# A change to a kernel

A Trainium2 kernel in Tile. Each change is traced through the code before it is run; then its result is given, and at the end why.

## The inputs

From the reference program:

~~~python
D_MODEL = 1024
BATCH = 1
SEQ = 1024
DEPTH = 1
MIX_WIDTH = D_MODEL
MLA_WIDTH = MIX_WIDTH // 2
RET_WIDTH = MIX_WIDTH - MLA_WIDTH
MLA_HEADS = 4
MLA_NOPE_DIM = 128
MLA_ROPE_DIM = 64
MLA_QK_DIM = MLA_NOPE_DIM + MLA_ROPE_DIM
MLA_V_DIM = MLA_WIDTH // MLA_HEADS
MLA_Q_RANK = 256
MLA_KV_RANK = 128
Q_BLOCK = 128
RET_HEADS = 4
RET_HEAD_DIM = RET_WIDTH // RET_HEADS
RET_CHUNK = 128
MEM_TOKENS = 256
CROSS_HEADS = 4
CROSS_HEAD_DIM = D_MODEL // CROSS_HEADS
N_GROUPS = 4
EXPERTS_PER_GROUP = 8
N_EXPERTS = N_GROUPS * EXPERTS_PER_GROUP
TOP_K = 2
EXPERT_FF = 256
ROPE_BASE = 10000.0
EPS = 1e-6
NEG_INF = -1e30
IN_SPLITS = (MLA_Q_RANK, MLA_KV_RANK, MLA_ROPE_DIM, RET_WIDTH, RET_WIDTH, RET_WIDTH, RET_WIDTH)
IN_COLS = sum(IN_SPLITS)
kernel_name = 'hybrid_mla_retention_hmoe_block'
~~~

The reference program's inputs, by name, type and shape:

~~~text
x: float32 [1, 1024, 1024]
mem: float32 [1, 256, 1024]
positions: int32 [1, 1024]
attn_norm_g: float32 [1, 1024]
w_in: float32 [1, 1024, 2496]
mla_q_norm_g: float32 [1, 256]
mla_w_uq: float32 [1, 256, 768]
mla_kv_norm_g: float32 [1, 128]
mla_w_ukv: float32 [1, 128, 1024]
mla_q_qk_g: float32 [1, 192]
mla_k_qk_g: float32 [1, 192]
ret_gn_g: float32 [1, 512]
w_out: float32 [1, 1024, 1024]
cross_norm_g: float32 [1, 1024]
mem_norm_g: float32 [1, 1024]
cross_w_q: float32 [1, 1024, 1024]
cross_w_kv: float32 [1, 1024, 2048]
cross_q_qk_g: float32 [1, 256]
cross_k_qk_g: float32 [1, 256]
cross_w_o: float32 [1, 1024, 1024]
moe_norm_g: float32 [1, 1024]
router_w_group: float32 [1, 1024, 4]
router_b_group: float32 [1, 4]
router_w_expert: float32 [1, 1024, 32]
router_b_expert: float32 [1, 32]
expert_w_gate: float32 [1, 32, 1024, 256]
expert_w_up: float32 [1, 32, 1024, 256]
expert_w_down: float32 [1, 32, 256, 1024]
~~~

## The kernel

This version passes the check below. Parts that the changes do not touch are left out, as marked.

~~~python
import math
from contextlib import ExitStack
import numpy as np
import concourse.bass as bass
import concourse.tile as tile
from concourse import mybir
from concourse._compat import with_exitstack
import concourse._compat as _compat
def _quiet(msg, *args, **kwargs):
    pass
_compat.warn_once_per_call_stack = _quiet
_compat.log.warn_once_per_call_stack = _quiet
# ... lines 13 to 21 left out
OP = mybir.AluOpType
AX = mybir.AxisListType
PSUM = bass.MemoryType.PSUM
DRAM = bass.MemoryType.DRAM
S = 1024
D = 1024
NT = 8
EPS = 1e-6
NE = 32
FF = 256
CAP = 128
OUT_ROWS = S + 128
# ... lines 34 to 43 stand in the diff
C1 = 6.28125
# ... lines 45 to 48 left out
def shape_constants():
    lg = np.log(1.0 - 2.0 ** (-5.0 - np.arange(NH)))
    t = np.arange(S, dtype=np.float64) + 1.0
# ... lines 52 to 62 left out
    c["slot"][:, 128] = S + j
# ... lines 64 to 66 left out
    f = np.float32(10000.0) ** (-np.arange(half, dtype=np.float32) / np.float32(half))
# ... lines 68 to 70 left out
_CONST_NAMES = ["ident", "tri", "neg", "dec", "freq", "tok", "slot", "pick"]
# ... lines 72 to 88 stand in the diff
        mm(out, sH, mL, start=False, stop=False)
        mm(out, sL, mH, start=False, stop=stop)
    def split(self, H, L, src, scale=None):
        nc = self.nc
        if scale is None:
            nc.scalar.activation(H, src, AF.Copy)
            nc.vector.tensor_tensor(L, src, H.bitcast(F32), OP.subtract)
        else:
            nc.scalar.activation(H, src, AF.Copy, scale=scale)
# ... lines 98 to 105 left out
    def wpiece(self, srcs, n, gains, name):
        raw = self.wtile().rearrange("p (k n) -> p k n", k=2)
        H = self.W.tile([128, 2, 512], F32R, name="wh", tag="wh", bufs=WB)
        L = self.W.tile([128, 2, 512], F32R, name="wl", tag="wl", bufs=WB)
# ... lines 110 to 133 left out
    def constants(self):
        nc, a, sm = self.nc, self.a, self.sm
        self.ident = sm.tile([128, 128], F32, name="ident", bufs=1)
        nc.sync.dma_start(self.ident, a["c_ident"])
        self.mhalf = sm.tile([128, 1], F32, name="mhalf", bufs=1)
        nc.gpsimd.memset(self.mhalf, -0.5)
        warm = sm.tile([128, 1], F32, name="warm", bufs=1)
        nc.gpsimd.tensor_tensor(warm, self.mhalf, self.mhalf, OP.mult)
        nc.gpsimd.tensor_tensor(warm, warm, self.mhalf, OP.pow)
        self.gain = {}
        self.load_gain("attn_norm_g", 8)
    def late_constants(self):
# ... lines 146 to 152 stand in the diff
        self.identb = sm.tile([128, 128], BF, name="identb", bufs=1)
        nc.vector.tensor_copy(self.identb, self.ident)
        self.dec = sm.tile([128, NT, 2, NH], F32, name="dec", bufs=1)
# ... lines 156 to 163 left out
    def pos_tables(self):
        nc, a, sm = self.nc, self.a, self.sm
        pi = sm.tile([128, NT], I32, name="posi", bufs=1)
        nc.sync.dma_start(pi, a["positions"][0].rearrange("(t p) -> p t", p=128))
        pf = sm.tile([128, NT], F32, name="posf", bufs=1)
# ... lines 169 to 186 stand in the diff
            nc.vector.scalar_tensor_tensor(fl(red), fl(n), -C3, fl(red), OP.mult, OP.add)
# ... lines 188 to 194 stand in the diff
    def mla_tables(self):
        nc, sm = self.nc, self.sm
        self.rt = {}
        gg = []
        for name in ("mla_q_qk_g", "mla_k_qk_g"):
            g = self.a[name][0]
            gb = self.small([128, 64], "gb")
            nc.sync.dma_start(gb, g[128:192].partition_broadcast(128))
# ... lines 203 to 210 stand in the diff
                nc.vector.tensor_tensor(Sn[:, :, s], self.sin[s][:, :, ::2], bc(1 - s), OP.mult)
# ... lines 212 to 234 stand in the diff
            self.nc.scalar.activation(t[:, :m * 128], tr[:, :m * 128], AF.Copy)
        return [t[:, i * 128:(i + 1) * 128] for i in range(m)]
    def square(self, acc, src, scale=1.0):
        n = 1
        for k in src.shape[1:]:
# ... lines 240 to 242 left out
        self.nc.scalar.activation(j, src, AF.Square, accum_out=acc, scale=scale)
# ... lines 244 to 247 left out
    def wtile(self, name="raw"):
        return self.W.tile([128, 1024], F32, name=name, tag="raw", bufs=3)
    def phase_a(self):
        nc, a, sm = self.nc, self.a, self.sm
        x = a["x"][0]
        self.ss1 = sm.tile([128, NT], F32, name="ss1", bufs=1)
        self.ssx = sm.tile([128, NT, 2], F32, name="ssx", bufs=1)
        self.r1 = sm.tile([128, NT], F32, name="r1", bufs=1)
        self.xT = []
        w_in = a["w_in"][0]
        wc = None
        for tb in range(NT):
            xt = self.wtile("xin")
# ... lines 261 to 267 stand in the diff
                t0 = {1: 0, 3: 2, 7: 4}[tb]
                nc.vector.tensor_tensor(self.ss1[:, t0:tb + 1], self.ssx[:, t0:tb + 1, 0], self.ssx[:, t0:tb + 1, 1],
                                        OP.add)
                self.inv_rms(self.r1[:, t0:tb + 1], self.ss1[:, t0:tb + 1], D, "r1")
# ... lines 272 to 280 stand in the diff
            nc.sync.dma_start(self.cd[tb * 128:(tb + 1) * 128, :], c)
            if "c" in self.dbg:
                nc.sync.dma_start(self.dbg["c"][tb * 128:(tb + 1) * 128, :], c)
    def phase_b(self):
        nc, a, sm = self.nc, self.a, self.sm
# ... lines 286 to 288 left out
        vs = sm.tile([128, NT, NH], F32, name="vs", bufs=1)
        nc.vector.tensor_tensor(vs, self.dec[:, :, 0, :], r2[:, :, None].to_broadcast([128, NT, NH]), OP.mult)
        os = sm.tile([128, NT, NH], F32, name="os", bufs=1)
        nc.vector.tensor_tensor(os, self.dec[:, :, 1, :], self.r1[:, :, None].to_broadcast([128, NT, NH]), OP.mult)
        rh = sm.tile([128, NT], F32, name="rh", bufs=1)
        nc.vector.tensor_scalar(rh, self.r1, 0.5, None, OP.mult)
# ... lines 295 to 313 stand in the diff
                t1 = wk[:, :256].rearrange("p (q s c) -> p q s c", q=2, s=2)
                nc.vector.tensor_tensor(t1, y, self.cos[:, tb, None, None, :].to_broadcast([128, 2, 2, 64]), OP.mult)
                qk = wk[:, 256:].rearrange("p (q s c) -> p q s c", q=2, s=2)
                for s in range(2):
                    nc.vector.tensor_tensor(qk[:, :, s], y[:, :, 1 - s],
# ... lines 319 to 329 stand in the diff
                o = sc[:, 128:256]
# ... lines 331 to 333 left out
                if tb < NT - 1:
                    nc.tensor.matmul(state[:, :128], qkf[:, 128:], v, start=(tb == 0), stop=(tb == NT - 2),
                                     skip_group_check=True)
                    ssb = self.small([128, 128], "ssb")
                    nc.scalar.activation(ssb, state[:, :128], AF.Copy)
# ... lines 339 to 357 left out
    def rope_mla(self, out, y, tb, name, heads):
        nc = self.nc
        C, Sn = self.rt[name]
# ... lines 361 to 366 left out
    def phase_c(self):
        nc, a, sm = self.nc, self.a, self.sm
# ... lines 369 to 372 left out
        wukv = self.wpiece([wkv[:, i * 512:(i + 1) * 512] for i in range(2)], 512, [gkv, gkv], "ukv")
# ... lines 374 to 394 stand in the diff
                    self.square(st[:, 4 + 2 * i + h:5 + 2 * i + h], p[:, h, 0])
                nc.scalar.activation(vn[:, 2 * i:2 * i + 2], p[:, :, 1], AF.Copy)
                pk.append(p)
            V.append(vn)
# ... lines 399 to 405 stand in the diff
                    self.square(st[:, 2 * i + h:2 * i + h + 1], p[:, h])
                q = self.slot([128, 3, 128], name="qn")
# ... lines 408 to 417 stand in the diff
            self.inv_rms(f, st, 192, "f8")
            fq = self.small([128, 4], "fq")
            nc.vector.tensor_scalar(fq, f[:, :4], 192 ** -0.5, None, OP.mult)
            kn = self.slot([128, NH, 128], name="kn")
            for i in range(2):
                nc.vector.tensor_tensor(kn[:, 2 * i:2 * i + 2], pk[i][:, :, 0],
                                        f[:, 4 + 2 * i:6 + 2 * i, None].to_broadcast([128, 2, 128]), OP.mult)
            krt = self.slot([128, 512], name="krt")
            kr1 = krt[:, 256:320].rearrange("p (h s c) -> p h s c", h=1, s=2)
            self.rope_mla(kr1, c[:, None, 384:448].rearrange("p h (s c) -> p h s c", s=2), tb, "mla_k_qk_g", 1)
# ... lines 428 to 443 stand in the diff
                rows = slice(64 * hh, 64 * hh + 64)
# ... lines 445 to 451 stand in the diff
                             g < ng - 1)
                    if g == ng - 1:
                        nc.tensor.matmul(s[:, k1 - k0 - 128:k1 - k0], self.identb, self.negb, start=False, stop=True)
                    nc.vector.tensor_reduce(mx[:, g:g + 1], sn, axis=AX.X, op=OP.max)
                    sc.append((sn, k0, k1))
# ... lines 457 to 459 left out
                nc.vector.scalar_tensor_tensor(nb, mx[:, 0:1], -1.0, fq[:, h:h + 1], OP.mult, OP.mult)
# ... lines 461 to 467 stand in the diff
                if ng == 2:
# ... lines 469 to 471 left out
                PT = []
# ... lines 473 to 479 stand in the diff
            oa = self.slot([128, NH, 128], name="oa")
            nc.scalar.activation(oa, po.rearrange("p (h c) -> p h c", h=NH), AF.Copy)
            for dst in [self.mad] + ([self.dbg["mixa"]] if "mixa" in self.dbg else []):
                nc.sync.dma_start(dst.rearrange("(h v) t -> v h t", h=NH)[:, :, tk], oa)
    def phase_d(self):
        nc, a, sm = self.nc, self.a, self.sm
        x = a["x"][0]
        go = sm.tile([128, 8], F32, name="go", bufs=1)
        nc.vector.memset(go[:, :4], 1.0)
        nc.sync.dma_start(go[:, 4:8], a["ret_gn_g"][0].rearrange("(k p) -> p k", p=128))
        self.sx1 = sm.tile([128, NT, 2], F32, name="sx1", bufs=1)
        w = a["w_out"][0]
        oT = [None] * NT
        self.x1T = [[] for _ in range(NT)]
        for c in range(2):
            cols = slice(c * 512, (c + 1) * 512)
            wc = self.wchunk(lambda k: w[k * 128:(k + 1) * 128, cols], 512, go)
            for tb in range(NT):
                rows = slice(tb * 128, (tb + 1) * 128)
                if c == 0:
                    ma = self.slot([128, NH, 128], name="ma")
# ... lines 501 to 516 stand in the diff
        t = self.small([128, NT], "t8")
        nc.vector.tensor_tensor(t, self.sx1[:, :, 0], self.sx1[:, :, 1], OP.add)
        self.inv_rms(self.rx1, t, D, "rx1")
    def phase_e0(self):
        nc, a, sm = self.nc, self.a, self.sm
# ... lines 522 to 528 left out
        mT = []
        for m in range(2):
            mt = self.wtile("mem")
            nc.sync.dma_start(mt, a["mem"][0][m * 128:(m + 1) * 128, :])
            sq = self.small([128, 4], "sqm")
            for i in range(2):
                self.square(sq[:, i:i + 1], mt[:, i * 512:(i + 1) * 512])
# ... lines 536 to 552 stand in the diff
                ph = p.rearrange("p (h c) -> p h c", h=2)
                st = self.small([128, 2], "stk")
                for h in range(2):
                    self.square(st[:, h:h + 1], ph[:, h])
                f = self.small([128, 2], "fk")
# ... lines 558 to 564 stand in the diff
                    ms = slice(m * 128, (m + 1) * 128)
                    self.split(self.cK[h][0][:, d, ms], self.cK[h][1][:, d, ms], tr[:, i * 128:(i + 1) * 128],
                               ggc[:, d:d + 1])
    def phase_e(self):
        nc, a, sm = self.nc, self.a, self.sm
        w = a["cross_w_q"][0]
        for c in range(2):
# ... lines 572 to 578 stand in the diff
                st = self.small([128, 2], "stq")
                for h in range(2):
                    self.square(st[:, h:h + 1], q[:, h * 256:(h + 1) * 256])
# ... lines 582 to 589 stand in the diff
                        self.mm3(s[:, h * 256:(h + 1) * 256], qT[2 * h + d][0], qT[2 * h + d][1], K[0][:, d], K[1][:, d],
                                 d == 0, d == 1)
                mx = self.small([128, 2], "cmx")
                nc.vector.tensor_reduce(mx, s.rearrange("p (h c) -> p h c", h=2), axis=AX.X, op=OP.max)
# ... lines 594 to 596 left out
                P = self.slot([128, 512], name="cP")
                for h in range(2):
                    hs = slice(h * 256, (h + 1) * 256)
                    nc.scalar.activation(P[:, hs], s[:, hs], AF.Exp, bias=nb[:, h:h + 1], scale=f[:, h:h + 1],
                                         accum_out=su[:, h:h + 1])
                rc = self.small([128, 2], "crc")
                nc.vector.reciprocal(rc, su)
# ... lines 604 to 611 stand in the diff
                    for m in range(2):
                        nc.tensor.matmul(po[:, i * 128:(i + 1) * 128], self.cV[m][c][:, vs], PT[2 * h + m],
                                         start=(m == 0), stop=(m == 1))
                oc = self.slot([128, 512], name="oc")
                nc.scalar.activation(oc, po, AF.Copy)
                for dst in [self.ocd] + ([self.dbg["oc"]] if "oc" in self.dbg else []):
                    nc.sync.dma_start(dst[c * 512:(c + 1) * 512, tb * 128:(tb + 1) * 128].rearrange(
                        "(k p) t -> p k t", p=128), oc.rearrange("p (k t) -> p k t", k=4))
    def phase_f(self):
        nc, a, sm = self.nc, self.a, self.sm
# ... lines 622 to 628 left out
        oT = [None] * NT
        x2 = [None] * NT
        s2 = sm.tile([128, NT, 3], F32, name="s2", bufs=1)
        r2 = sm.tile([128, NT], F32, name="rx2", bufs=1)
        for c in range(2):
            cols = slice(c * 512, (c + 1) * 512)
            wc = self.wchunk(lambda k: w[k * 128:(k + 1) * 128, cols], 512, None)
            for tb in range(NT):
                rows = slice(tb * 128, (tb + 1) * 128)
# ... lines 638 to 651 stand in the diff
                if c == 0:
                    continue
                nc.sync.dma_start(self.out[rows, :], x2[tb])
                if "x2" in self.dbg:
# ... lines 656 to 662 stand in the diff
                                                   r2[:, tb:tb + 1], gb.rearrange("t (p k) -> t k p", k=8)[:, ks],
# ... lines 664 to 674 stand in the diff
                                         stop=(i + k == 4))
                nc.vector.tensor_copy(self.logits[:, tb], pl[:, :36])
        self.dump("logits", self.logits.rearrange("p t n -> p (t n)"))
    def route(self):
        nc, a, M = self.nc, self.a, self.M
        t = lambda n, name: M.tile([128, NT, n], F32, name=name, tag="g_" + name, bufs=1)
        bc = lambda ap, n: ap[:, None, :].to_broadcast([128, NT, n])
        col = lambda ap, n: ap.to_broadcast([128, NT, n])
# ... lines 683 to 690 left out
        slot = M.tile([128, 129], F32, name="slot", bufs=1)
# ... lines 692 to 742 left out
        for i in range(2):
            V.tensor_tensor(pw[i], pw[i], one, OP.mult)
            ohe = B[i][:, :, 2].rearrange("p t (g e) -> p t g e", g=4)
            V.tensor_tensor(ohe, ohg[:, :, :, None].to_broadcast([128, NT, 4, 8]),
                            oh[i][:, :, None, :].to_broadcast([128, NT, 4, 8]), OP.mult)
            V.tensor_tensor(B[i][:, :, 0], B[i][:, :, 2], tok[:, :, None].to_broadcast([128, NT, NE]), OP.mult)
            V.tensor_tensor(B[i][:, :, 1], B[i][:, :, 2], col(pw[i], NE), OP.mult)
        self.dump("B0", B[0].rearrange("p t s e -> p (t s e)"))
        self.dump("B1", B[1].rearrange("p t s e -> p (t s e)"))
        ind = M.tile([128, NT, NE], BF, name="ind", bufs=1)
        V.tensor_tensor(ind, B[0][:, :, 2], B[1][:, :, 2], OP.add)
        trib = M.tile([128, 128], BF, name="trib", bufs=1)
# ... lines 755 to 766 stand in the diff
        V.tensor_reduce(cnt, pc[:, :NE], axis=AX.X, op=OP.max)
# ... lines 768 to 771 left out
        wr = t(NE, "wr")
        place = [M.tile([128, NT], F32, name="place%d" % i, bufs=1) for i in range(2)]
        for i in range(2):
            V.tensor_tensor(wr, pr.rearrange("p (t e) -> p t e", t=NT), B[i][:, :, 2], OP.mult)
            V.tensor_reduce(place[i], wr, axis=AX.X, op=OP.add)
# ... lines 777 to 779 left out
        if "idx" in self.dbg:
            f = M.tile([128, NE], F32, name="idxf", bufs=1)
            V.tensor_copy(f, self.idx)
# ... lines 783 to 789 stand in the diff
                nc.vector.tensor_scalar(A, self.slotrow, self.place[i][:, t:t + 1], None, OP.is_equal)
                nc.tensor.matmul(pl, A, self.B[i][:, t].rearrange("p s e -> p (s e)"), start=(t + i == 0),
                                 stop=(t + i == NT))
        gate = M.tile([128, NE], F32, name="gate", tag="gate", bufs=2)
        nc.vector.tensor_copy(gate, pl[:, NE:2 * NE])
        ix = M.tile([128, NE], F32, name="ixf", tag="ixf", bufs=2)
        nc.vector.tensor_scalar(ix, pl[:, 2 * NE:], -1.0, 1.0, OP.mult, OP.add)
        idx = M.tile([128, NE], I32, name="idx", tag="idx", bufs=2)
        nc.vector.scalar_tensor_tensor(idx, ix, self.slotcol, pl[:, :NE], OP.mult, OP.add)
        return idx, gate
    def overflow(self):
        tc, nc, a, M = self.tc, self.nc, self.a, self.M
        wg, wu, wd = a["expert_w_gate"][0], a["expert_w_up"][0], a["expert_w_down"][0]
        n = nc.values_load(self.nch[0:1, 0:1], min_val=1, max_val=NCHUNK)
        with tc.For_i(1, n):
# ... lines 805 to 809 left out
            with tc.For_i(0, NE) as e:
# ... lines 811 to 815 left out
                nc.gpsimd.indirect_dma_start(out=xg[:CAP], out_offset=None, in_=self.hmd,
                                             in_offset=bass.IndirectOffsetOnAxis(ap=ic[:CAP, :1], axis=0),
                                             bounds_check=S - 1, oob_is_err=False)
                raw = [M.tile([128, 8 * FF], F32, name="raw", tag="raw", bufs=RAWB) for _ in range(3)]
                nc.sync.dma_start(raw[0], wg[bass.ds(e, 1)].rearrange("o (p k) n -> p (o k n)", k=8))
                nc.sync.dma_start(raw[1], wu[bass.ds(e, 1)].rearrange("o (p k) n -> p (o k n)", k=8))
# ... lines 822 to 843 stand in the diff
                    nc.scalar.activation(y[:, i * 512:(i + 1) * 512], py, AF.Copy)
                nc.gpsimd.indirect_dma_start(out=self.out, out_offset=bass.IndirectOffsetOnAxis(ap=ic[:CAP, :1], axis=0),
                                             in_=y[:CAP], in_offset=None, compute_op=OP.add)
    def expert_act(self, p, gate):
        nc, M = self.nc, self.M
# ... lines 849 to 851 left out
        pj = lambda ap: ap.rearrange("t (p j) -> t j p", j=2)
        nc.vector.scalar_tensor_tensor(act, pj(sl), gate, pj(p[:, FF:]), OP.mult, OP.mult)
        return act.rearrange("t j p -> t (j p)")
    def moe(self):
        nc, a, M = self.nc, self.a, self.M
# ... lines 857 to 864 left out
        for e in range(NE):
# ... lines 866 to 869 left out
            raw = [M.tile([128, 8 * FF], F32, name="raw", tag="raw", bufs=RAWB) for _ in range(3)]
# ... lines 871 to 873 left out
            W = []
            for j in range(4):
                H = M.tile([128, 2, 2, FF], F32R, name="H", tag="H", bufs=HB)
                L = M.tile([128, 2, 2, FF], F32R, name="L", tag="L", bufs=HB)
                for i in range(2):
                    self.split(H[:, :, i], L[:, :, i],
                               raw[i].rearrange("p (k n) -> p k n", k=8)[:, 2 * j:2 * j + 2])
                W += [(H[:, k].rearrange("p s n -> p (s n)"), L[:, k].rearrange("p s n -> p (s n)")) for k in range(2)]
            Wd = []
            for j in range(2):
                H = M.tile([128, D], F32R, name="H", tag="H", bufs=HB)
                L = M.tile([128, D], F32R, name="L", tag="L", bufs=HB)
                self.split(H, L, raw[2][:, j * D:(j + 1) * D])
# ... lines 887 to 902 stand in the diff
            self.split(aH, aL, tr[:, :FF])
# ... lines 904 to 910 stand in the diff
# ... lines 911 to 913 left out
    def run(self):
        tc = self.tc
# ... lines 916 to 922 stand in the diff
            self.cd = dr.tile([S, 448], F32, name="cd")
            self.mrd = dr.tile([S, 512], F32, name="mrd")
            self.mad = dr.tile([512, S], F32, name="mad")
# ... lines 926 to 953 stand in the diff
# ... lines 954 to 976 left out
~~~

## The check

Each version is built for the chip and then run in the instruction-level simulator with its race detector on. The run must end, and the outputs must be finite and agree with the reference within bounds. A version can fail by a data race, a semaphore race, a deadlock, NaN or inf, wrong values, a read of memory that it has not written, or a refusal by the build. The simulator fills memory that was never written with NaN and refuses most reads of bytes that still belong to an earlier tile. Tile gives a tile its slot at its first write; tiles of one tag take their slots in the order in which the code first writes them, while other ready work may be reordered; a deadlock over slots is found when the kernel is built. The race detector takes semaphore waits and drains, with what follows from them, as order. Queue order serves between TensorE's matmuls and transposes, except in the row-tile case below; on another engine it does not order a compute instruction's write after an earlier compute instruction's read, whatever the distance. It also counts as data races, when nothing orders them, two engines on one PSUM bank and 32-partition quadrant, reads included; two matmuls from different row tiles of one tiling mode into one bank and quadrant; and two Pool instructions in which different Q7 cores both read or both write the same 16 partitions, the cores being counted from each operand's start partition. A wait on an engine's compute instruction covers its earlier compute instructions. Most reads of SBUF or PSUM bytes last written under another tensor's name are refused, padding included.

## Change 1, to the kernel above

~~~diff
--- before.py
+++ after.py
@@ -34,10 +34,6 @@
 NCHUNK = -(-S // CAP)
 NH = 4
 WB = 4
-TS = 42
-MMB = 5
-SMB = 1
-TRB = 2
 RAWB = 8
 HB = 8
 TWO_PI = 2.0 * math.pi
@@ -72,17 +68,17 @@
 class Layer:
     def __init__(self, tc, a, out, dbg=None, stop=None):
         self.tc, self.nc, self.a, self.out, self.dbg, self.stop = tc, tc.nc, a, out, dbg or {}, stop
-    def slot(self, shape, dtype=F32, name="t"):
-        return self.T.tile(shape, dtype, name=name, tag="T")
+    def slot(self, shape, dtype=F32, name="t", bufs=2):
+        return self.P.tile(shape, dtype, name=name, tag=name, bufs=bufs)
     def small(self, shape, name, dtype=F32, bufs=2):
         return self.sm.tile(shape, dtype, name=name, tag=name, bufs=bufs)
-    def mmbank(self, n=512, name="mm"):
-        t = self.ps.tile([128, 512], F32, name=name, tag="mm", bufs=MMB)
+    def bank(self, role, n=512):
+        t = self.ps.tile([128, 512], F32, name="ps_" + role, tag=role, bufs=self.banks[role])
         return t[:, :n]
-    def trbank(self, name="tr"):
-        return self.ps.tile([128, 512], F32, name=name, tag="tr", bufs=TRB)
-    def smbank(self, name="smp"):
-        return self.ps.tile([128, 512], F32, name=name, tag="sm", bufs=SMB)
+    def psum(self, **banks):
+        assert sum(banks.values()) <= 8
+        self.banks = banks
+        return self.tc.tile_pool(name="ps_" + "_".join(banks), bufs=1, space=PSUM, reuse_waits="tile")
     def mm3(self, out, sH, sL, mH, mL, start, stop):
         mm = self.nc.tensor.matmul
         mm(out, sH, mH, start=start, stop=False)
@@ -146,7 +142,7 @@
         nc, a, sm = self.nc, self.a, self.sm
         self.tri = sm.tile([128, 128], F32, name="tri", bufs=1)
         nc.sync.dma_start(self.tri, a["c_tri"])
-        negf = self.slot([128, 128], name="negf")
+        negf = self.slot([128, 128], name="negf", bufs=1)
         nc.sync.dma_start(negf, a["c_neg"])
         self.negb = sm.tile([128, 128], BF, name="negb", bufs=1)
         nc.vector.tensor_copy(self.negb, negf)
@@ -169,18 +165,18 @@
         nc.vector.tensor_copy(pf, pi)
         fr = sm.tile([128, 64], F32, name="freq", bufs=1)
         nc.sync.dma_start(fr, a["c_freq"])
-        ang = self.slot([128, NT, 64], name="ang")
+        ang = self.slot([128, NT, 64], name="ang", bufs=1)
         for t in range(NT):
             nc.vector.tensor_scalar(ang[:, t], fr, pf[:, t:t + 1], None, OP.mult)
-        self.cos = self.slot([128, NT, 64], name="cos")
-        sn = self.slot([128, NT, 64], name="sn")
+        self.cos = self.slot([128, NT, 64], name="cos", bufs=1)
+        sn = self.slot([128, NT, 64], name="sn", bufs=1)
         for dst, sh in ((self.cos, math.pi / 2), (sn, 0.0)):
-            n = self.slot([128, NT, 64], name="n")
+            n = self.slot([128, NT, 64], name="n", bufs=1)
             nc.vector.tensor_scalar(n, ang, 1.0 / TWO_PI, MAGIC + sh / TWO_PI if sh == 0.0 else 0.25, OP.mult, OP.add)
             if sh:
                 nc.vector.tensor_scalar(n, n, MAGIC, None, OP.add)
             nc.vector.tensor_scalar(n, n, MAGIC, None, OP.subtract)
-            red = self.slot([128, NT, 64], name="red")
+            red = self.slot([128, NT, 64], name="red", bufs=1)
             fl = lambda x: x.rearrange("p t c -> p (t c)")
             nc.vector.scalar_tensor_tensor(fl(red), fl(n), -C1, fl(ang), OP.mult, OP.add)
             nc.vector.scalar_tensor_tensor(fl(red), fl(n), -C2, fl(red), OP.mult, OP.add)
@@ -188,7 +184,7 @@
             nc.vector.tensor_scalar(red, red, sh, PI_IN, OP.add, OP.min)
             nc.vector.tensor_scalar(red, red, -PI_IN, None, OP.max)
             nc.scalar.activation(dst, red, AF.Sin)
-        ms = self.slot([128, NT, 64], name="ms")
+        ms = self.slot([128, NT, 64], name="ms", bufs=1)
         nc.vector.tensor_scalar(ms, sn, -1.0, None, OP.mult)
         self.sin = [ms, sn]
         self.mla_tables()
@@ -203,8 +199,8 @@
             gn = self.small([128, 1], "gn")
             nc.sync.dma_start(gn, g[0:128][:, None])
             gg.append(gn)
-            C = self.slot([128, NT, 2, 32], name="C" + name)
-            Sn = self.slot([128, NT, 2, 32], name="S" + name)
+            C = self.tab.tile([128, NT, 2, 32], F32, name="C" + name, bufs=1)
+            Sn = self.tab.tile([128, NT, 2, 32], F32, name="S" + name, bufs=1)
             for s in range(2):
                 bc = lambda i: gb[:, None, i * 32:(i + 1) * 32].to_broadcast([128, NT, 32])
                 nc.vector.tensor_tensor(C[:, :, s], self.cos[:, :, ::2], bc(s), OP.mult)
@@ -212,23 +208,23 @@
             self.rt[name] = (C, Sn)
         self.ggn = sm.tile([128, 1], F32, name="ggn", bufs=1)
         nc.vector.tensor_tensor(self.ggn, gg[0], gg[1], OP.mult)
-    def split_T(self, src, m, pool):
-        H = pool.tile([128, 512], F32R, name="TH", tag="T")
-        L = pool.tile([128, 512], F32R, name="TL", tag="T")
+    def split_T(self, src, m, name, bufs):
+        H = self.slot([128, 512], F32R, name + "H", bufs)
+        L = self.slot([128, 512], F32R, name + "L", bufs)
         self.split(H[:, :m * 128], L[:, :m * 128], src)
         return [(H[:, i * 128:(i + 1) * 128], L[:, i * 128:(i + 1) * 128]) for i in range(m)]
-    def to_T(self, src, nblk, pool):
+    def to_T(self, src, nblk, name, bufs, role="tr"):
         xt = []
         for b in range(0, nblk, 4):
             m = min(4, nblk - b)
-            tr = self.trbank()
+            tr = self.bank(role)
             self.transposes(tr, src[:, b * 128:(b + m) * 128], m)
-            xt += self.split_T(tr[:, :m * 128], m, pool)
+            xt += self.split_T(tr[:, :m * 128], m, name, bufs)
         return xt
-    def to_T1(self, src, m, vector=False):
-        tr = self.trbank()
+    def to_T1(self, src, m, name, bufs, vector=False, role="tr"):
+        tr = self.bank(role)
         self.transposes(tr, src, m)
-        t = self.slot([128, 512], name="TF")
+        t = self.slot([128, 512], F32, name, bufs)
         if vector:
             self.nc.vector.tensor_copy(t[:, :m * 128], tr[:, :m * 128])
         else:
@@ -261,7 +257,7 @@
             nc.sync.dma_start(xt, x[tb * 128:(tb + 1) * 128, :])
             for i in range(2):
                 self.square(self.ssx[:, tb, i:i + 1], xt[:, i * 512:(i + 1) * 512])
-            self.xT.append(self.to_T(xt, 8, self.X))
+            self.xT.append(self.to_T(xt, 8, "xT", 2 * NT))
             if tb == 0:
                 wc = self.wchunk(lambda k: w_in[k * 128:(k + 1) * 128, 0:448], 448, self.gain["attn_norm_g"])
             if tb in (1, 3, 7):
@@ -272,9 +268,9 @@
         self.late_constants()
         self.css = sm.tile([128, NT, 4], F32, name="css", bufs=1)
         for tb in range(NT):
-            p = self.mmbank(448)
+            p = self.bank("pj", 448)
             self.project(p, self.xT[tb], wc)
-            c = self.slot([128, 448], name="c")
+            c = self.slot([128, 448], name="c", bufs=3)
             nc.scalar.activation(c, p, AF.Copy, scale=self.r1[:, tb:tb + 1])
             for i, (o, n) in enumerate(((0, 256), (256, 128), (384, 64))):
                 self.square(self.css[:, tb, i:i + 1], c[:, o:o + n])
@@ -295,19 +291,19 @@
         for h in range(NH):
             wc = self.wchunk(lambda k: w_in[k * 128:(k + 1) * 128, 448:2496].rearrange(
                 "p (g c) -> p g c", g=4)[:, :, h * 128:(h + 1) * 128], 512, self.gain["attn_norm_g"])
-            state = self.ps.tile([128, 512], F32, name="state", tag="sm", bufs=SMB)
+            state = self.bank("st")
             mv = self.small([128, NT, 2], "mv")
-            sg = [self.slot([128, 4, 128], name="sg") for _ in range(2)]
-            mixr = [self.slot([128, 4, 128], name="mixr") for _ in range(2)]
+            sg = [self.slot([128, 4, 128], name="sg", bufs=4) for _ in range(2)]
+            mixr = [self.slot([128, 4, 128], name="mixr", bufs=4) for _ in range(2)]
             ssb = None
             for tb in range(NT):
-                p = self.mmbank()
+                p = self.bank("pj")
                 self.project(p, self.xT[tb], wc)
                 tg = self.small([128, 128], "tg")
                 nc.scalar.activation(tg, p[:, 384:512], AF.Tanh, scale=rh[:, tb:tb + 1])
                 nc.vector.scalar_tensor_tensor(sg[tb // 4][:, tb % 4], tg, 1.0, p[:, 384:512], OP.add, OP.mult)
-                wk = self.slot([128, 512], name="wk")
-                w2 = self.slot([128, 512], name="w2")
+                wk = self.slot([128, 512], name="wk", bufs=3)
+                w2 = self.slot([128, 512], name="w2", bufs=3)
                 v = w2[:, 256:384]
                 nc.scalar.activation(v, p[:, 256:384], AF.Copy, scale=vs[:, tb, h:h + 1])
                 y = p[:, :256].rearrange("p (q s c) -> p q s c", q=2, s=2)
@@ -319,11 +315,11 @@
                                             self.sin[s][:, tb, None, :].to_broadcast([128, 2, 64]), OP.mult)
                 qkf = wk[:, 256:]
                 nc.vector.tensor_tensor(qkf, qkf, wk[:, :256], OP.add)
-                tr = self.trbank()
+                tr = self.bank("tr")
                 self.transposes(tr, qkf, 2)
                 qkT = w2[:, :256]
                 nc.scalar.activation(qkT, tr[:, :256], AF.Copy)
-                sc = self.trbank()
+                sc = self.bank("sc")
                 nc.tensor.matmul(sc[:, :128], qkT[:, 128:], qkT[:, :128], start=True, stop=True)
                 sT = w2[:, 384:]
                 nc.vector.tensor_tensor(sT, sc[:, :128], self.tri, OP.mult)
@@ -374,21 +370,21 @@
         cs = sm.tile([128, NT, 2], F32, name="cs", bufs=1)
         for i, n in enumerate((256, 128)):
             self.inv_rms(cs[:, :, i], self.css[:, :, i], n, "cs")
-        KN = [self.X.tile([128, NH, S], F32R, name="KN%d" % i, tag="KN%d" % i, bufs=1) for i in range(2)]
-        KR = [self.X.tile([128, 2, S], F32R, name="KR%d" % i, tag="KR%d" % i, bufs=1) for i in range(2)]
+        KN = [self.slot([128, NH, S], F32R, "KN%d" % i, 1) for i in range(2)]
+        KR = [self.slot([128, 2, S], F32R, "KR%d" % i, 1) for i in range(2)]
         V = []
         for tb in range(NT):
             tk = slice(tb * 128, (tb + 1) * 128)
-            c = self.slot([128, 448], name="c")
+            c = self.slot([128, 448], name="c", bufs=3)
             nc.sync.dma_start(c, self.cd[tk, :])
             nc.vector.tensor_scalar(c[:, :256], c[:, :256], cs[:, tb, 0:1], None, OP.mult)
             nc.vector.tensor_scalar(c[:, 256:384], c[:, 256:384], cs[:, tb, 1:2], None, OP.mult)
-            cT = self.to_T(c, 3, self.T)
+            cT = self.to_T(c, 3, "cT", 2, "trp")
             st = self.small([128, 8], "st8")
             pk = []
-            vn = self.X.tile([128, NH, 128], F32, name="vn", tag="T")
+            vn = self.slot([128, NH, 128], F32, "vn", NT)
             for i in range(2):
-                p = self.mmbank()
+                p = self.bank("pj")
                 self.mm3(p, cT[2][0], cT[2][1], wukv[i][0], wukv[i][1], True, True)
                 p = p.rearrange("p (h s c) -> p h s c", h=2, s=2)
                 for h in range(2):
@@ -399,7 +395,7 @@
             nc.vector.tensor_tensor(st[:, 4:8], st[:, 4:8], self.css[:, tb, 2:3].to_broadcast([128, 4]), OP.add)
             qT = []
             for i in range(2):
-                p = self.mmbank(384)
+                p = self.bank("pj", 384)
                 self.project(p, cT[:2], wuq[i])
                 p = p.rearrange("p (h c) -> p h c", h=2)
                 for h in range(2):
@@ -408,10 +404,10 @@
                 nc.scalar.activation(q[:, :2], p[:, :, :128], AF.Copy)
                 self.rope_mla(q[:, 2].rearrange("p (h s c) -> p h s c", h=2, s=2),
                               p[:, :, 128:].rearrange("p h (s c) -> p h s c", s=2), tb, "mla_q_qk_g", 2)
-                tr = self.trbank()
+                tr = self.bank("trp")
                 self.transposes(tr, q.rearrange("p k c -> p (k c)"), 3)
-                H = self.slot([128, 3, 128], F32R, name="qTH")
-                L = self.slot([128, 3, 128], F32R, name="qTL")
+                H = self.slot([128, 3, 128], F32R, name="qTH", bufs=4)
+                L = self.slot([128, 3, 128], F32R, name="qTL", bufs=4)
                 self.split(H, L, tr[:, :384].rearrange("p (k c) -> p k c", k=3))
                 qT.append((H, L))
             f = self.small([128, 8], "f8")
@@ -428,16 +424,16 @@
             kr = krt[:, :256].rearrange("p (h c) -> p h c", h=NH)
             nc.vector.tensor_tensor(kr, kr1.rearrange("p h s c -> p h (s c)").to_broadcast([128, NH, 64]),
                                     f[:, 4:8, None].to_broadcast([128, NH, 64]), OP.mult)
-            tr = self.trbank()
+            tr = self.bank("trp")
             self.transposes(tr, kn.rearrange("p k c -> p (k c)"), 4)
             self.split(KN[0][:, :, tk], KN[1][:, :, tk], tr.rearrange("p (k c) -> p k c", k=4), self.ggn)
-            tr = self.trbank()
+            tr = self.bank("trp")
             self.transposes(tr, kr.rearrange("p k c -> p (k c)"), 2)
             self.split(KR[0][:, :, tk], KR[1][:, :, tk], tr[:, :256].rearrange("p (k c) -> p k c", k=2))
             nk = tb + 1
             groups = {5: [(0, 384), (384, 640)]}.get(nk) or [(k, min(k + 512, nk * 128)) for k in range(0, nk * 128, 512)]
             ng = len(groups)
-            po = self.smbank("po")
+            po = self.bank("po")
             for h in range(NH):
                 i, hh = divmod(h, 2)
                 qH, qL = qT[i]
@@ -445,7 +441,7 @@
                 mx = self.small([128, 4], "mx")
                 sc = []
                 for g, (k0, k1) in enumerate(groups):
-                    s = self.mmbank()
+                    s = self.bank("sc")
                     sn = s[:, :k1 - k0]
                     self.mm3(sn, qH[:, hh], qL[:, hh], KN[0][:, h, k0:k1], KN[1][:, h, k0:k1], True, False)
                     self.mm3(sn, qH[rows, 2], qL[rows, 2], KR[0][rows, i, k0:k1], KR[1][rows, i, k0:k1], False,
@@ -461,7 +457,7 @@
                 su = self.small([128, 2], "su")
                 P = []
                 for g, (sn, k0, k1) in enumerate(sc):
-                    pt = self.slot([128, 512], name="P")
+                    pt = self.slot([128, 512], name="P", bufs=6)
                     nc.scalar.activation(pt[:, :k1 - k0], sn, AF.Exp, bias=nb, scale=fq[:, h:h + 1],
                                          accum_out=su[:, g:g + 1])
                     P.append(pt)
@@ -473,7 +469,7 @@
                 for g, (sn, k0, k1) in enumerate(sc):
                     n = k1 - k0
                     nc.vector.tensor_scalar(P[g][:, :n], P[g][:, :n], rc, None, OP.mult)
-                    PT += self.to_T1(P[g], n // 128)
+                    PT += self.to_T1(P[g], n // 128, "PT", 6)
                 for kb in range(nk):
                     nc.tensor.matmul(po[:, h * 128:(h + 1) * 128], V[kb][:, h], PT[kb], start=(kb == 0),
                                      stop=(kb == nk - 1))
@@ -501,16 +497,18 @@
                     nc.sync.dma_start(ma, self.mad.rearrange("(h v) t -> v h t", h=NH)[:, :, rows])
                     mr = self.slot([128, 512], name="mr")
                     nc.sync.dma_start(mr, self.mrd[rows, :])
-                    oT[tb] = self.split_T(ma.rearrange("p h c -> p (h c)"), 4, self.T)
-                    oT[tb] += self.to_T(mr, 4, self.T)
-                xr = self.slot([128, 512], name="xr")
+                    oT[tb] = self.split_T(ma.rearrange("p h c -> p (h c)"), 4, "oT", 2 * NT)
+                    oT[tb] += self.to_T(mr, 4, "oT", 2 * NT)
+                xr = self.slot([128, 512], name="xr", bufs=4)
                 nc.sync.dma_start(xr, x[rows, cols])
-                p = self.mmbank()
+                p = self.bank("pj")
                 self.project(p, oT[tb], wc)
                 nc.vector.tensor_tensor(xr, p, xr, OP.add)
                 nc.sync.dma_start(self.x1d[rows, cols], xr)
                 self.square(self.sx1[:, tb, c:c + 1], xr)
-                self.x1T[tb] += self.to_T(xr, 4, self.X)
+                P, self.P = self.P, self.X
+                self.x1T[tb] += self.to_T(xr, 4, "x1T", 2 * NT)
+                self.P = P
                 if "x1" in self.dbg:
                     nc.sync.dma_start(self.dbg["x1"][rows, cols], xr)
         self.rx1 = sm.tile([128, NT], F32, name="rx1", bufs=1)
@@ -536,17 +534,17 @@
             nc.vector.tensor_tensor(sq[:, 2:3], sq[:, 0:1], sq[:, 1:2], OP.add)
             self.inv_rms(sq[:, 3:4], sq[:, 2:3], D, "rm")
             nc.vector.tensor_scalar(mt, mt, sq[:, 3:4], None, OP.mult)
-            mT.append(self.to_T(mt, 8, self.T))
+            mT.append(self.to_T(mt, 8, "mT", 4))
         w = a["cross_w_kv"][0]
-        self.cK = [[self.slot([128, 2, 256], F32R, name="cK") for _ in range(2)] for _ in range(NH)]
+        self.cK = [[self.slot([128, 2, 256], F32R, "cK", 8) for _ in range(2)] for _ in range(NH)]
         self.cV = [[None, None] for _ in range(2)]
         for c in range(4):
             wc = self.wchunk(lambda k: w[k * 128:(k + 1) * 128, c * 512:(c + 1) * 512], 512, self.gain["mem_norm_g"])
             for m in range(2):
-                p = self.mmbank()
+                p = self.bank("pj")
                 self.project(p, mT[m], wc)
                 if c >= 2:
-                    v = self.slot([128, 512], name="cVn")
+                    v = self.slot([128, 512], F32, "cVn", 4)
                     nc.scalar.activation(v, p, AF.Copy)
                     self.cV[m][c - 2] = v
                     continue
@@ -558,7 +556,7 @@
                 self.inv_rms(f, st, 256, "fk")
                 kn = self.slot([128, 2, 256], name="ckn")
                 nc.vector.tensor_tensor(kn, ph, f[:, :, None].to_broadcast([128, 2, 256]), OP.mult)
-                tr = self.trbank()
+                tr = self.bank("tr")
                 self.transposes(tr, kn.rearrange("p h c -> p (h c)"), 4)
                 for i in range(4):
                     h, d = 2 * c + i // 2, i % 2
@@ -572,7 +570,7 @@
             wc = self.wchunk(lambda k: w[k * 128:(k + 1) * 128, c * 512:(c + 1) * 512], 512, self.gain["cross_norm_g"])
             for tb in range(NT):
                 r = self.rx1[:, tb:tb + 1]
-                p = self.mmbank()
+                p = self.bank("pj")
                 self.project(p, self.x1T[tb], wc)
                 q = self.slot([128, 512], name="cq")
                 nc.scalar.activation(q, p, AF.Copy, scale=r)
@@ -582,8 +580,8 @@
                 f = self.small([128, 2], "fcq")
                 self.inv_rms(f, st, 256, "fcq")
                 nc.vector.tensor_scalar(f, f, 1.0 / 16, None, OP.mult)
-                qT = self.to_T(q, 4, self.T)
-                s = self.mmbank()
+                qT = self.to_T(q, 4, "qT", 2)
+                s = self.bank("sc")
                 for h in range(2):
                     K = self.cK[2 * c + h]
                     for d in range(2):
@@ -604,8 +602,8 @@
                 for h in range(2):
                     hs = slice(h * 256, (h + 1) * 256)
                     nc.vector.tensor_scalar(P[:, hs], P[:, hs], rc[:, h:h + 1], None, OP.mult)
-                PT = self.to_T1(P, 4, True)
-                po = self.smbank("cpo")
+                PT = self.to_T1(P, 4, "PT", 2, True, "trb")
+                po = self.bank("po")
                 for i in range(4):
                     h, d = divmod(i, 2)
                     vs = slice(h * 256 + d * 128, h * 256 + d * 128 + 128)
@@ -638,14 +636,14 @@
                 if c == 0:
                     oT[tb] = []
                     for i in range(2):
-                        oc = self.slot([128, 4, 128], name="ocl")
+                        oc = self.slot([128, 4, 128], name="ocl", bufs=4)
                         nc.sync.dma_start(oc, self.ocd[i * 512:(i + 1) * 512, rows].rearrange("(k p) t -> p k t", p=128))
-                        oT[tb] += self.split_T(oc.rearrange("p k t -> p (k t)"), 4, self.T)
+                        oT[tb] += self.split_T(oc.rearrange("p k t -> p (k t)"), 4, "oT", 2 * NT)
                 if c == 0:
-                    x2[tb] = self.X.tile([128, D], F32, name="x2", tag="x2", bufs=10)
+                    x2[tb] = self.slot([128, D], F32, "x2", 10)
                 xr = x2[tb][:, cols]
                 nc.sync.dma_start(xr, self.x1d[rows, cols])
-                p = self.mmbank()
+                p = self.bank("pj")
                 self.project(p, oT[tb], wc)
                 nc.vector.tensor_tensor(xr, p, xr, OP.add)
                 self.square(s2[:, tb, c:c + 1], xr)
@@ -656,7 +654,7 @@
                     nc.sync.dma_start(self.dbg["x2"][rows, :], x2[tb])
                 nc.vector.tensor_tensor(s2[:, tb, 2:3], s2[:, tb, 0:1], s2[:, tb, 1:2], OP.add)
                 self.inv_rms(r2[:, tb:tb + 1], s2[:, tb, 2:3], D, "rx2")
-                hm = self.X.tile([128, 8, 128], F32, name="hm", tag="hm", bufs=3)
+                hm = self.slot([128, 8, 128], F32, "hm", 3)
                 for i in range(2):
                     ks = slice(4 * i, 4 * i + 4)
                     nc.vector.scalar_tensor_tensor(hm[:, ks], x2[tb].rearrange("t (p k) -> t k p", k=8)[:, ks],
@@ -664,11 +662,11 @@
                                                    OP.mult, OP.mult)
                 hmf = hm.rearrange("t k p -> t (k p)")
                 nc.sync.dma_start(self.hmd[rows, :], hmf)
-                pl = self.smbank("pl")
+                pl = self.bank("pl")
                 for i in range(2):
-                    tr = self.trbank()
+                    tr = self.bank("tr")
                     self.transposes(tr, hmf[:, i * 512:(i + 1) * 512], 4)
-                    hT = self.slot([128, 512], name="hT")
+                    hT = self.slot([128, 512], F32, "hT", 4)
                     nc.scalar.activation(hT, tr, AF.Copy)
                     for k in range(4):
                         nc.tensor.matmul(pl[:, :36], hT[:, k * 128:(k + 1) * 128], wr[:, 4 * i + k], start=(i + k == 0),
@@ -755,12 +753,12 @@
         V.tensor_tensor(trib, self.tri, self.ident, OP.subtract)
         ones = M.tile([128, 128], BF, name="ones", bufs=1)
         V.memset(ones, 1.0)
-        pr = self.mmbank(NT * NE)
+        pr = self.bank("ab", NT * NE)
         nc.tensor.matmul(pr, trib, ind.rearrange("p t e -> p (t e)"), start=True, stop=False)
         for t0 in range(NT - 1):
             nc.tensor.matmul(pr[:, (t0 + 1) * NE:], ones, ind[:, t0:t0 + 1].to_broadcast([128, NT - 1 - t0, NE]),
                              start=False, stop=(t0 == NT - 2))
-        pc = self.smbank("pc")
+        pc = self.bank("tr")
         for t0 in range(NT):
             nc.tensor.matmul(pc[:, :NE], ones, ind[:, t0], start=(t0 == 0), stop=(t0 == NT - 1))
         cnt = M.tile([128, 1], F32, name="cnt", bufs=1)
@@ -783,7 +781,7 @@
             nc.sync.dma_start(self.dbg["idx"], f)
     def lists(self):
         nc, M = self.nc, self.M
-        pl = self.mmbank(3 * NE)
+        pl = self.bank("py", 3 * NE)
         for t in range(NT):
             for i in range(2):
                 A = M.tile([128, 128], F32, name="A", tag="A", bufs=3)
@@ -822,22 +820,22 @@
                 nc.sync.dma_start(raw[2], wd[bass.ds(e, 1)].rearrange("o (p k) n -> p (o k n)", k=2))
                 xT = M.tile([128, D], F32, name="xT", tag="y", bufs=2)
                 for b in range(2):
-                    tr = self.trbank()
+                    tr = self.bank("tr")
                     self.transposes(tr, xg[:, b * 512:(b + 1) * 512], 4)
                     nc.vector.tensor_copy(xT[:, b * 512:(b + 1) * 512], tr)
-                p = self.mmbank()
+                p = self.bank("ab")
                 for i in range(2):
                     for k in range(8):
                         nc.tensor.matmul(p[:, i * FF:(i + 1) * FF], xT[:, k * 128:(k + 1) * 128],
                                          raw[i][:, k * FF:(k + 1) * FF], start=(k == 0), stop=(k == 7))
                 act = self.expert_act(p, gc)
-                tr = self.trbank()
+                tr = self.bank("tr")
                 self.transposes(tr, act, 2)
                 aT = M.tile([128, FF], F32, name="sl", tag="sl", bufs=2)
                 nc.vector.tensor_copy(aT, tr[:, :FF])
                 y = M.tile([128, D], F32, name="y", tag="y", bufs=2)
                 for i in range(2):
-                    py = self.mmbank()
+                    py = self.bank("py")
                     for j in range(2):
                         nc.tensor.matmul(py, aT[:, j * 128:(j + 1) * 128],
                                          raw[2][:, j * D + i * 512:j * D + (i + 1) * 512], start=(j == 0), stop=(j == 1))
@@ -887,16 +885,16 @@
                 Wd.append((H, L))
             xT = []
             for b in range(2):
-                tr = self.trbank()
+                tr = self.bank("tr")
                 self.transposes(tr, xg[:, b * 512:(b + 1) * 512], 4)
                 H = M.tile([128, 512], F32R, name="xH", tag="xH", bufs=4)
                 L = M.tile([128, 512], F32R, name="xL", tag="xL", bufs=4)
                 self.split(H, L, tr)
                 xT += [(H[:, i * 128:(i + 1) * 128], L[:, i * 128:(i + 1) * 128]) for i in range(4)]
-            p = self.mmbank()
+            p = self.bank("ab")
             self.project(p, xT, W)
             act = self.expert_act(p, self.gate[:, e:e + 1])
-            tr = self.trbank()
+            tr = self.bank("tr")
             self.transposes(tr, act, 2)
             aH = M.tile([128, FF], F32R, name="aH", tag="aH", bufs=2)
             aL = M.tile([128, FF], F32R, name="aL", tag="aL", bufs=2)
@@ -904,7 +902,7 @@
             y = M.tile([128, D], F32, name="y", tag="y", bufs=2)
             for i in range(2):
                 cs = slice(i * 512, (i + 1) * 512)
-                py = self.mmbank()
+                py = self.bank("py")
                 self.project(py, [(aH[:, j * 128:(j + 1) * 128], aL[:, j * 128:(j + 1) * 128]) for j in range(2)],
                              [(w[0][:, cs], w[1][:, cs]) for w in Wd])
                 nc.scalar.activation(y[:, cs], py, AF.Copy)
@@ -916,7 +914,6 @@
         with ExitStack() as es:
             E = es.enter_context
             self.sm = E(tc.tile_pool(name="sm", bufs=1))
-            self.ps = E(tc.tile_pool(name="ps", bufs=1, space=PSUM))
             dr = E(tc.tile_pool(name="dr", bufs=1, space=DRAM))
             self.x1d = dr.tile([S, D], F32, name="x1d")
             self.hmd = dr.tile([S, D], F32, name="hmd")
@@ -926,28 +923,34 @@
             self.ocd = dr.tile([D, S], F32, name="ocd")
             self.ixd = dr.tile([128, NE], I32, name="ixd")
             self.gtd = dr.tile([128, NE], F32, name="gtd")
-            with ExitStack() as es2:
-                E2 = es2.enter_context
-                self.W = E2(tc.tile_pool(name="W", bufs=1))
-                self.T = E2(tc.tile_pool(name="T", bufs=TS))
-                for ph in ("ab", "c", "d", "f"):
-                    with tc.tile_pool(name="X" + ph, bufs=8 if ph == "c" else 32, reuse_waits="tile") as self.X:
-                        if ph == "ab":
-                            self.constants()
-                            self.phase_a()
-                            self.phase_b()
-                        elif ph == "c":
-                            self.phase_c()
-                        elif ph == "d":
-                            self.phase_d()
-                            if self.stop != "d":
-                                self.phase_e0()
-                                self.phase_e()
-                        elif ph == "f":
-                            self.phase_f()
-                    if self.stop and self.stop in ph or self.stop == "e" and ph == "d":
+            pool = lambda name: tc.tile_pool(name=name, bufs=1, reuse_waits="tile")
+            with pool("W") as self.W:
+                with pool("tab") as self.tab:
+                    with pool("A") as self.P, self.psum(pj=3, tr=2, sc=2, st=1) as self.ps:
+                        self.constants()
+                        self.phase_a()
+                        self.phase_b()
+                    if self.stop == "b":
                         return
-            with tc.tile_pool(name="M", bufs=1, reuse_waits="tile") as self.M:
+                    with pool("C") as self.P, self.psum(pj=2, trp=1, sc=3, tr=1, po=1) as self.ps:
+                        self.phase_c()
+                if self.stop == "c":
+                    return
+                with pool("X") as self.X:
+                    with pool("D") as self.P, self.psum(pj=4, tr=4) as self.ps:
+                        self.phase_d()
+                    if self.stop == "d":
+                        return
+                    with pool("E") as self.P, self.psum(pj=2, tr=2, sc=2, trb=1, po=1) as self.ps:
+                        self.phase_e0()
+                        self.phase_e()
+                if self.stop == "e":
+                    return
+                with pool("F") as self.P, self.psum(pj=4, tr=3, pl=1) as self.ps:
+                    self.phase_f()
+                if self.stop == "f":
+                    return
+            with pool("M") as self.M, self.psum(ab=2, py=3, tr=3) as self.ps:
                 self.route()
                 self.moe()
                 self.overflow()
~~~

### Trace

1. The hunks, in order.
- Constants `TS`, `MMB`, `SMB`, `TRB` go.
- `slot` draws from `self.P` with `tag=name`, `bufs=2` by default. `mmbank`, `trbank` and `smbank` become `bank(role)`, one tag per role. `psum(...)` opens one PSUM pool per phase.
- `late_constants`, `pos_tables`: `negf`, `ang`, `cos`, `sn`, `n`, `red`, `ms` get one slot each in the phase pool.
- `mla_tables`: `C` and `Sn` move to pool `tab`.
- `split_T`, `to_T`, `to_T1`: named tags and counts.
- Phase a: `xT` 16, `c` 3, role `pj`. Phase b: `st`, `pj`, `tr`, `sc`; `sg` and `mixr` 4, `wk` and `w2` 3.
- Phase c: `KN`, `KR`, `vn`, `c`, `cT`, `qTH`, `qTL`, `P`, `PT`; roles `pj`, `trp`, `sc`, `tr`, `po`.
- Phases d, e0, e, f: `oT`, `x1T` (through a swap of `self.P`), `mT`, `cK`, `cVn`, `qT`, `x2`, `hm`, `hT`; per-role banks.
- Route, lists, overflow, moe: roles `ab`, `py`, `tr`.
- `run`: pools `W`, `tab`, `A`, `C`, `X`, `D`, `E`, `F`, `M`, opened in this order.

2. Bank sums. A is 3+2+2+1 = 8; C is 2+1+3+1+1 = 8; D is 4+4 = 8; E is 2+2+2+1+1 = 8; F is 4+3+1 = 8; M is 2+3+3 = 8. Each tile `[128, 512]` F32 is 2 KiB, one bank by the Trainium skill's PSUM page, and there are 8 banks. The assert holds in all six.

3. Table lifetimes: does a phase read a tile whose pool has closed? `self.cos` and `self.sin` live in `A`. Phase b reads them inside `A`. `mla_tables` is called at the end of `pos_tables` and writes `C` and `Sn` into `tab`, which stays open round `C`. `rope_mla` takes `self.rt[name]`, so phase c reads `tab`. `tri`, `negb`, `ident`, `identb` are in `sm`. `x1T` is in `X`, open round `D` and `E`. This closes at `with pool("tab") as self.tab:`.

4. Phase a slots. For tb = 0 `to_T(xt, 8, ...)` makes blocks b = 0 and 4, so two `xTH` and two `xTL`. After tb = 7 there are 16 of each, equal to `2 * NT`. All stay live through phase b, and none is needed beyond 16. `pj` has three banks; each `p` is read by one activation and freed.

5. Phase b slots. Per head `sg` and `mixr` take two each of four, so head 2 waits for head 0's readers, which are complete without anything of head 2. `state` has one bank per head; the next head's first state matmul waits for the last `ssb` copy of the previous head, which does not need the next head. `tr` and `sc` are separate roles. `wk` and `w2` are used within one tb, with 3 slots. No cycle shows in the printed lines.

6. Phase c, role `pj` with two banks, at tb = 0. First loop, i = 0: `p = self.bank("pj")`, written by `self.mm3(p, ...)`: bank 1. Then `pk.append(p)`. i = 1: bank 2, also appended. The squares and the `vn` copy read them, but these are not the last reads. The last reads are `nc.vector.tensor_tensor(kn[:, 2 * i:2 * i + 2], pk[i][:, :, 0], f[:, 4 + 2 * i:6 + 2 * i, None]...)`. `p` was only rearranged, so `pk[i]` is the PSUM tile itself and not a copy.

7. Second loop, i = 0: `p = self.bank("pj", 384)`, first written by `self.project(p, cT[:2], wuq[i])`. It is the third `pj` tile, and `psum(pj=2, ...)` gives two. It must wait until `pk[0]` is released, that is, until the first `kn` multiply has run. Can that multiply run without the query projection? It reads `f`. `f` comes from `self.inv_rms(f, st, 192, "f8")`, which takes all eight columns of `st`. Columns 0 to 3 come from `self.square(st[:, 2 * i + h:2 * i + h + 1], p[:, h])`, where `p` is the query projection.

8. The chain therefore runs: query `project` (tb 0, i 0) waits for a `pj` slot; the slot waits for the read of `pk[0]` by `kn`; `kn` waits for `f`; `f` waits for `st[:, 0:1]`; that waits for the square of the query `p`; that waits for the query `project`. It is a closed ring at the first trip.

9. Could reordering free a bank? Tiles of one tag are first written in code order, so the query tile cannot pass ahead of the two `pk` tiles; even if it did, the second query tile and both `pk` tiles would need at least three places when the dependence on `st` is counted: the first query `p` can be freed after its copies, but code order forbids it. The other roles do not lend banks. In the earlier version `MMB = 5` covered the two `pk` banks and left three. Now nothing is left. The ring is found when slots are given out at the build.

10. Remaining phase c slots, briefly. `vn` 8 = NT; `qTH` 4 with two per tb; `P` and `PT` 6 with at most two groups per head; `sc` 3 with at most two. These are sufficient. `trp` is one bank, and each transposed result is split before the next is needed.

11. Space. Is there a refusal first? `W` is 3·4 + 4·4 + 4·4 = 44 KiB from the printed tiles. `tab` is 8 KiB. `A` holds 64 (`xT`) + 12.5 (tables) + 5.25 + 12 + 16, about 110 KiB. `C` holds 32 + 16 + 5.25 + 8 + 16 + 3 + 12 + 4 + 4 + 12 + 12 + 4, about 128 KiB, so 180 KiB with `W` and `tab`. `D` with `X` holds 64 + 64 + 4 + 4 + 8 = 144 KiB, or 188 KiB with `W`. `sm` stands partly in lines left out, so the total for `D` cannot be formed; the printed `sm` tiles are small. The Trainium skill's SBUF page gives about 208 KiB usable, which leaves about 20 KiB for `sm`.

12. Later phases. In d, `oT` takes two pairs per tb, 16 in all; `x1T` takes one pair per c and tb, 16 in all, in `X` by the swap. In e0, `mT` needs 4, `cK` 8, `cVn` 4, all met. In e, `pj`'s `p` is copied to `cq` before `sc` is used. In f, `oT` 16, `x2` 8 of 10. In M, `pr` holds one `ab` bank through `place`, and `pc` sits in `tr`; neither waits on a later tile of its role.

13. Weighing. The phase c ring over `pj` needs no particular schedule: two held banks, a third first write, and a release that depends on that third tile. It comes from printed lines alone. The unformed space total in `D` is only a possibility, and the sums leave room. The forecast is a deadlock over PSUM slots found at the build, at tb = 0 of phase c.

Verdict before the run: it deadlocks (chance of passing: 2 in 100).

### Result

The version deadlocked.

~~~text
DeadlockException: Deadlock detected!
Tile wh_4793 (needed by I-4797, InstActivation from kernel.py::93) is waiting for a slot of tag 'wh' (without tag= or offset=, a tile's tag is its name) of pool 'W' (bufs=4); all of that tag's slots are held by wh_2578, wh_2587, wh_2596, wh_4784.
Tile raw_5275 (needed by I-5278, InstDMACopy from kernel.py::110) is waiting for a slot of tag 'raw' (without tag= or offset=, a tile's tag is its name) of pool 'W' (bufs=3); all of that tag's slots are held by raw_4792, raw_4801, raw_4810.
Tile c_3499 (needed by I-3500, InstDMACopy from kernel.py::379) is waiting for a slot of tag 'c' (without tag= or offset=, a tile's tag is its name) of pool 'C' (bufs=3); all of that tag's slots are held by c_2824, c_3041, c_3266.
Tile krt_3135 (needed by I-3138, InstTensorTensor from kernel.py::360) is waiting for a slot of tag 'krt' (without tag= or offset=, a tile's tag is its name) of pool 'C' (bufs=2); all of that tag's slots are held by krt_2709, krt_2918.
Tile ps_pj_2648 (needed by I-2649, InstMatmult from kernel.py::84) is waiting for a slot of tag 'pj' of pool 'ps_pj_trp_sc_tr_po' (bufs=2); all of that tag's slots are held by ps_pj_2629, ps_pj_2638.
If the tiles on a line above must be live at the same time, raise bufs= for their tag or give some of them another tag.
  line 976, in kernel: with tile.TileContext(nc) as tc:
~~~

## Trying a fix

Steps 6 to 8 found it: `ps_pj_2629` and `ps_pj_2638` are the two `pk` tiles, and `ps_pj_2648` is the first query projection. `pj` needs a third bank; all eight are assigned, and `sc`, with at most two live groups, can give one up.

~~~diff
--- before.py
+++ after.py
@@ -933,5 +933,5 @@
                     if self.stop == "b":
                         return
-                    with pool("C") as self.P, self.psum(pj=2, trp=1, sc=3, tr=1, po=1) as self.ps:
+                    with pool("C") as self.P, self.psum(pj=3, trp=1, sc=2, tr=1, po=1) as self.ps:
                         self.phase_c()
                 if self.stop == "c":
~~~

The query tiles take turns in the third `pj` bank, since their squares, copies and rope need neither `f` nor `kn`. Then `kn` frees both `pk` banks. The sum stays 3+1+2+1+1 = 8 and SBUF is unchanged. `sc` now has exactly the two banks that a head with `ng == 2` holds. The waits on `krt`, `c`, `wh` and `raw` should follow the ring away. A fault hidden in a later phase is the remaining, smaller risk. Chance of passing: 90 in 100.

The patched version passed the check.

The patch cures the fault, and the version passes the check; it was not run on a chip. It keeps the per-role banks. It gives up the third `sc` bank, so when `ng == 2` the first score tile of the next head too must wait for one of the current head to be released. Moving the query loop ahead of the `wukv` loop, with `pj=2`, would be another mend, not run.

## Why change 1 failed

A tag needs one bank for each tile of it whose release depends on a tile of the same tag still to be written, and at least one more for that later tile. In phase c the two tiles in `pk` wait for `f`, and `f` needs the squares of the query projections, so `pj` needs three. Before the change `MMB = 5` left three banks of the shared tag beside the two held.

On a chip. The build stops while the instructions are being ordered, so no program exists and nothing reaches a chip.

The trace in hindsight. The forecast was right, and steps 6 to 8 decided it.

Step 9 is false in "would need at least three places when the dependence on `st` is counted": its own next clause frees the first query tile after its copies, so query tiles written first could pass through two banks in turn. Code order alone forbids that.

Step 11's total for `D` rested on left-out `sm` lines; the patched version leaves the SBUF pools unchanged and passes, so that doubt closes.

To carry over. When a shared PSUM tag is split into per-role tags with fewer banks, count the tiles of each role still held at every first write of that role, and check whether releasing them depends on the tile about to be written or on a later tile of that role.
